# A change to a kernel

A Trainium2 kernel in raw Bass. Each change is traced through the code before it is run; then its result is given, and at the end why.

## The inputs

From the reference program:

~~~python
D_MODEL = 1024
BATCH = 1
SEQ = 512
DEPTH = 1
D_MIX = D_MODEL
D_RWKV = D_MIX // 2
D_S5 = D_MIX - D_RWKV
RWKV_HEAD = 64
N_RWKV_HEADS = D_RWKV // RWKV_HEAD
LORA_W = 64
LORA_A = 64
LORA_G = 128
S5_CH = 16
N_S5_GROUPS = D_S5 // S5_CH
S5_STATE = 64
D_FF = ((8 * D_MODEL // 3 + 255) // 256) * 256
D_SHIFT = 3 * D_RWKV + LORA_W + LORA_A + LORA_G
D_IN = D_SHIFT + D_S5
NORM_EPS = 1e-6
LNX_EPS = 64e-5
DT_MIN = 1e-3
DT_MAX = 1e-1
DEPTH_2 = 2
GROUP_WIDTH = D_MODEL // 2
D_MIX_2 = 3 * GROUP_WIDTH
BLOCK = 128
RMS_EPS = 1e-6
NEG_INF = -1e30
MLA_HEADS = 8
MLA_NOPE_DIM = 64
MLA_ROPE_DIM = 32
MLA_QK_DIM = MLA_NOPE_DIM + MLA_ROPE_DIM
MLA_V_DIM = 64
MLA_Q_LORA = 256
MLA_KV_LORA = 128
ROPE_THETA = 10000.0
CONV_DIM = GROUP_WIDTH
CONV_WIDTH = 3
SWA_HEADS = 8
SWA_KV_HEADS = 2
SWA_GROUP = SWA_HEADS // SWA_KV_HEADS
SWA_HEAD_DIM = 64
SWA_WINDOW = 128
IN_COLS = sum(IN_SPLITS)
_drawn_inputs = setup_inputs
def setup_inputs(seed=0):
    out = dict(first_inputs(seed))
    for name, value in second_inputs(seed + 1).items():
        if name != "x":
            out[name + "_2"] = value
    return out
def setup_inputs(seed=0):
    import zlib
    import numpy as np
    out = dict(_drawn_inputs(seed))
    spreads = {}
    factors = {'b_ada': 2.753,
     'rw_a0': 4.243,
     'rw_lnx_w': 3.896,
     'rw_lnx_b': 8.0,
     's5_a_re': 8.0,
     's5_b_glu': 8.0,
     'norm_g_2': 2.782,
     'mla_q_a_norm_2': 8.0,
     'mla_kv_a_norm_2': 8.0,
     'mla_q_norm_2': 8.0,
     'mla_k_norm_2': 8.0,
     'swa_q_norm_2': 8.0,
     'swa_k_norm_2': 8.0,
     'swa_sinks_2': 4.698}
    for name, (base, spread) in spreads.items():
        noise = np.random.default_rng([zlib.crc32(name.encode()), seed]).standard_normal(out[name].shape)
        drawn = base * np.exp(spread * noise) if base else spread * noise
        out[name] = __import__('jax').numpy.asarray(drawn.astype(out[name].dtype))
    for name, factor in factors.items():
        out[name] = (out[name] * factor).astype(out[name].dtype)
    return out
~~~

## The kernel

This version passes the check below. Parts that the changes do not touch are left out, as marked.

~~~python
import math
import numpy as np
import concourse.bass as bass
from concourse import mybir
from contextlib import ExitStack
F32 = mybir.dt.float32
F32R = mybir.dt.float32r
ALU = mybir.AluOpType
ACT = mybir.ActivationFunctionType
AX = mybir.AxisListType
T = 512
NT = 8
# ... lines 13 to 16 left out
SBUF = 229344
FIRST = [12, 13, 4, 5, 0, 8]
# ... lines 19 to 27 stand in the diff
DECAY = math.exp(-0.5)
PCOLS = {}
def _pcols():
    at = 0
    for name, n in [("b_ada", 48), ("mu", 14), ("w0", 4), ("a0", 4), ("k_k", 4), ("k_a", 4), ("r_k", 4),
# ... lines 33 to 42 left out
CC = {}
# ... lines 44 to 52 left out
EPS6, EPSLN, TENLN2, C1E24, HPI = range(5)
# ... lines 54 to 91 left out
    def inc(self, *events):
        self.n += self.step
        for event in events:
            self.at[event] = self.n
        return self.sem, self.step
SOFAR = "all that was signalled so far"
class Count:
    def then_inc(self, *a, **kw):
        return self
# ... lines 101 to 103 left out
class Plan:
    def __init__(self, nc, d, out):
        self.nc, self.d, self.out = nc, d, out
        self.signals, self.bank, self.order, self.tiles = {}, {}, [], {}
        self.whole = set()
    def s(self, name, step=1):
        if name not in self.signals:
            self.signals[name] = Signal(name, step)
        return self.signals[name]
# ... lines 113 to 131 left out
        self.ada = put("ada", 48)
        self.nst = put("nst", 612)
# ... lines 134 to 138 left out
    def C(self, name):
        s, n = CC[name]
        return self.cst[:, s:s + n]
    def kc(self, i):
        s, _ = CC["k"]
        return self.cst[:, s + i:s + i + 1]
    def pc(self, name, i=0, n=1):
        s, _ = PCOLS[name]
        return self.par[:, s + i:s + i + n]
# ... lines 148 to 155 left out
    def region(self, kb, *shape):
        n = int(np.prod(shape))
        s = int(kb * 256)
        assert s + n <= self.AF, (kb, shape, self.AF)
        a = self.ar[:, s:s + n]
        if len(shape) == 1:
            return a
        names = "abcdef"[:len(shape)]
        return a.rearrange(f"p ({' '.join(names)}) -> p {' '.join(names)}", **{x: y for x, y in zip(names[1:], shape[1:])})
    def wpair(self, u):
        b = u % 2
        return [self.ring2[:, b * 2048 + i * 1024:b * 2048 + i * 1024 + 1024] for i in (0, 1)]
    def wraw(self, u):
        return self.homes[u] if u < EARLY else self.ring[:, u % RING * 1024:u % RING * 1024 + 1024]
    def landed(self, u):
        return self.s(f"e{u}" if u < EARLY else f"w{u % RING}", 16)
    def views(self):
        R = self.region
        self.cact32 = self.nst[:, 8:264].rearrange("p (r c) -> p r c", c=32)
        self.one_sc = self.nst[:, 536:544]
        self.homes = [*(R(4 * i, 1024) for i in range(7)), R(88, 1024), *(R(52 + 4 * i, 1024) for i in range(7)),
                      self.H[:, 6:8, :].rearrange("p a t -> p (a t)")]
        self.omm, self.omk = self.nst[:, 544:558], self.nst[:, 560:564]
        self.GC = self.nst[:, 572:604].rearrange("p (n c) -> p n c", n=4)
        self.r_, self.r2_, self.re_ = self.nst[:, 0:4], self.nst[:, 4:8], self.nst[:, 608:612]
        self.diag = self.nst[:, 8:520].rearrange("p (q t) -> p q t", q=4)
# ... lines 182 to 198 left out
        self.ZB, self.TMP = R(0, 14, 512), R(84, 2, 516)
        self.w2, self.g2 = R(88.125, 512), R(24, 512)
        self.YS, self.GQ = R(92, 4, 512), R(84, 4, 512)
        self.OS, self.OZ = self.YS, R(100, 4, 512)
        self.ZP = [self.pair(108 + 2 * n, 116 + 2 * n) for n in range(4)]
        self.rtmp = R(124, 3, 512)
        self.cols = [R(x, 1024) for x in (34, 34, 100, 104, 100, 104)]
        self.AR, self.B = R(28, 4, 8, 2, 64), R(44, 4, 512)
        self.RK, self.KK, self.VV = ([self.ZB[:, o + n, :] for n in range(4)] for o in (0, 4, 8))
        self.BV = self.RK
        self.M, self.LT, self.KA, self.KR, self.MT = (R(x, 4, 512) for x in (52, 60, 68, 76, 84))
        self.LL, self.PP = self.H[:, 0:4, :], R(68, 4, 512)
# ... lines 211 to 247 left out
class Engine:
    def __init__(self, k, e):
        self.k, self.e, self.passed, self.block, self.begun = k, e, {}, 0, set()
    def wait_ge(self, s, event):
        value = s.n if event is SOFAR else s.at[event] if s.sem is not None else s.at.get(event, 1)
        if self.passed.get(s.name, 0) < value:
            self.passed[s.name] = value
            self.e.wait_ge(s.sem, value)
# ... lines 256 to 262 left out
        for _ in range(n):
# ... lines 264 to 268 left out
    def units(self, n):
        for _ in range(n):
            self.block += 8
            self.whole_done(self.block // 8 - 1)
    def unit(self, u):
# ... lines 274 to 287 left out
        for _ in range(n):
# ... lines 289 to 307 left out
class Tensor(Engine):
# ... lines 309 to 313 left out
    def mm(self, out, lhsT, rhs, start, stop):
        return self.e.matmul(out, lhsT, rhs, start=start, stop=stop, skip_group_check=True)
# ... lines 316 to 324 left out
        bank, emptied = self.free.pop(0)
        for s, event in emptied:
            self.wait_ge(s, event)
        self.k.bank[use] = bank
# ... lines 329 to 347 left out
    def dense(self, tile, keys, rhs, out, each=None, start=True, stop=True):
# ... lines 349 to 382 left out
        self.play(PREP, z=self.in_proj(), p=self.prep(), m=self.s5_matrices(), s=s5)
        self.play(MIX, r=self.rwkv(), s=s5, a=self.ada_columns(), g=self.group_norm(), o=self.begin_outs())
# ... lines 385 to 398 left out
        ps = self.take(("h1", "sums"))
# ... lines 400 to 404 left out
    def ada_units(self, g, rows):
        k = self.k
        for r in rows:
# ... lines 408 to 410 left out
            if r == 0:
                for h in (0, 1):
                    self.take(("col", g, h))
# ... lines 414 to 416 left out
            for h in (0, 1):
                ins = self.mm(k.bank["col", g, h][q:q + 32, :], k.cact32[:, r, :], k.wraw(u)[:, h * 512:h * 512 + 512],
                              r < 4, r >= 4)
            ins.then_inc(*k.s("ada_pe").inc(("unit", u), *([("cols", g)] if r == 7 else [])))
            if r == 7:
                for h in (0, 1):
                    self.give(("col", g, h), (k.s("ada_act"), ("cols", g, h)))
    def ada_sum(self, g):
        k = self.k
        ps = self.take(("ada", g))
        self.wait_ge(k.s("ada_act"), ("cols", g, 1))
        for j in range(8):
            ins = self.mm(ps[:, j:j + 1], k.cols[g][:, j * 128:j * 128 + 128], k.C("ones")[:, 0:1], j == 0, True)
        ins.then_inc(*k.s("cols_pe").inc(g))
        self.give(("ada", g), (k.s("ada"), g))
    def ada_columns(self):
        for g in range(2, 6):
            self.ada_units(g, range(4))
            if g > 2:
                self.ada_sum(g - 1)
            yield
            self.ada_units(g, range(4, 8))
            yield
        self.ada_sum(5)
        yield
    def token_sums(self, name):
        k = self.k
        ps = self.take((name, "sums"))
        self.wait_ge(k.s("norm_acc"), (name, 7))
        for q in range(4):
            ins = self.mm(ps[:, q:q + 1], k.ntmp[name][:, 2, q * 128:q * 128 + 128], k.C("ones")[:, 0:1], q == 0, True)
        ins.then_inc(*k.s("norm_pe").inc((name, "sums")))
    def spread(self, name):
        k = self.k
        ps = self.take((name, "spread"))
        self.wait_ge(k.s("norm_dve"), (name, "diag"))
        for q in range(4):
            ins = self.mm(ps[:, q * 128:q * 128 + 128], k.C("ones"), k.diag[:, q, :], q == 0, True)
# ... lines 455 to 506 left out
    def s5_apply(self):
# ... lines 508 to 523 left out
        for _ in range(1 + 5):
            yield
        for half in range(2):
# ... lines 527 to 541 left out
            ins.then_inc(*pe.inc(("yg", half)))
            for q in qs:
                self.give(("yg", q), (act, ("yg", q)))
            yield
        for _ in range(4):
            yield
        for n in range(4):
            ps = self.take(("glu", n))
            each = [[(act, ("hi", r)), (k.s("s5_dve"), ("lo", r))] for r in range(4)]
            self.dense(("glu", n), [("glu", n, r) for r in range(4)], k.ZP, ps[:, :], each)
            self.give(("glu", n), (act, ("gate", n)))
            yield
        ps = self.take("s5norm")
        for n in range(4):
            self.wait_ge(act, ("sq", n))
            ins = self.mm(ps[:, :], k.C("ones"), k.rtmp[:, n % 2, :], n == 0, n == 3)
            ins.then_inc(*pe.inc(("sq", n)))
        self.give("s5norm", (act, "ln"))
        yield
        yield
    def prep(self):
# ... lines 563 to 794 left out
        ps = self.take((name, n))
# ... lines 796 to 881 left out
        ps = self.take((l, "lsum"))
# ... lines 883 to 890 left out
        ps = self.take((l, "ropet"))
# ... lines 892 to 934 left out
    def heads(self, l):
# ... lines 936 to 963 left out
        def C(h):
            ps = self.take((l, "pv", h))
            r = slice(64 * (h % 2), 64 * (h % 2) + 64)
            self.wait_ge(act, (l, "pt", h, 0))
            self.wait_ge(dve, (l, "pt", h, 2))
            self.wait_ge(k.s("qk_act"), (l, "v", 3))
            for j in range(4):
                ins = self.mm(ps[r, j * 128:512], k.MV[:, j, 64 * h:64 * h + 64],
                              k.PT[h % 2][:, T_AT[j]:T_AT[j] + 512 - 128 * j], j == 0, j == 3)
            ins.then_inc(*pe.inc((l, "pv", h)))
            self.give((l, "pv", h), (dve, (l, "y", h)))
# ... lines 975 to 986 left out
        ps = self.take((self.name, n))
        self.dense((self.name, n), [(self.name, n, r) for r in range(8)], k.Hs, ps[:, :])
# ... lines 989 to 1020 left out
        for _ in range(2):
# ... lines 1022 to 1052 left out
    def windows(self, l):
# ... lines 1054 to 1083 left out
        def C(n):
            ps = self.take((l, "so", n))
            kbs = range(1 if n == 0 else 0, 2)
            self.wait_ge(act, (l, "zt", n, 1, 1))
            if n:
                self.wait_ge(dve, (l, "zt", n, 1, 0))
            self.wait_ge(k.s("rest_act"), (l, "wv", 1))
            for g in range(2):
                for kb in kbs:
                    ins = self.mm(ps[64 * g:64 * g + 64, :], k.SV[:, n - 1 + kb, 64 * g:64 * g + 64],
                                  k.WP[n % 2][:, g, kb, :], kb == kbs[0], kb == 1)
            ins.then_inc(*pe.inc((l, "so", n)))
            self.give((l, "so", n), (act, (l, "so", n)))
# ... lines 1097 to 1105 left out
class Vector(Engine):
    def tt(self, out, a, b, op):
        return self.e.tensor_tensor(out=out, in0=a, in1=b, op=op)
    def ts(self, out, a, s1, op0, s2=None, op1=None):
        if s2 is None:
            return self.e.tensor_scalar(out=out, in0=a, scalar1=s1, scalar2=None, op0=op0)
        return self.e.tensor_scalar(out=out, in0=a, scalar1=s1, scalar2=s2, op0=op0, op1=op1)
    def stt(self, out, a, s, b, op0, op1):
        return self.e.scalar_tensor_tensor(out=out, in0=a, scalar=s, in1=b, op0=op0, op1=op1)
    def cp(self, out, a):
        return self.e.tensor_copy(out, a)
    def low(self, out, src, hi):
        return self.tt(out, src, hi.bitcast(F32), ALU.subtract)
    def unit(self, u):
        k = self.k
        hi, lo = k.wpair(u)
# ... lines 1122 to 1125 left out
    def program(self):
        k = self.k
        D = k.s("dense")
        self.wait_ge(k.s("in0", 16), "par")
        tables = self.s5_tables()
        for _ in range(14):
# ... lines 1132 to 1141 left out
        self.play(PREP, z=self.in_proj(tables), p=self.prep(), s=s5)
        self.play(MIX, r=self.rwkv(), s=s5, a=self.ada_columns(), g=self.group_norm(), o=self.begin_outs())
# ... lines 1144 to 1230 left out
    def norm_two_rows(self):
# ... lines 1232 to 1251 left out
        for r in range(8):
# ... lines 1253 to 1259 left out
            self.stt(x, X, k.pc("ng0", r), k.bank["g", "spread"][:, :], ALU.mult, ALU.mult).then_inc(*dve.inc(("g", "x", r)))
# ... lines 1261 to 1264 left out
    def shift_scale(self, g):
        k = self.k
        ps, a, o = k.bank["ada", g], k.s("ada"), 4 * g
        self.wait_ge(k.s("cols_pe"), g)
        self.tt(k.ada[:, o:o + 4], ps[:, 0:4], k.pc("b_ada", o, 4), ALU.add).then_inc(*a.inc(("shift", g)))
        self.stt(k.one_sc[:, o:o + 4], ps[:, 4:8], 1.0, k.pc("b_ada", 8 + o, 4), ALU.add, ALU.add).then_inc(*a.inc(g))
        self.wait_ge(a, g)
    def ada_read(self, g):
        k = self.k
        o = 8 * g
        self.wait_ge(k.s("cols_pe"), g)
        self.tt(k.ada[:, o:o + 8], k.bank["ada", g][:, 0:8], k.pc("b_ada", o, 8), ALU.add).then_inc(*k.s("ada").inc(g))
    def ada_columns(self):
        for g in range(2, 6):
            self.units(4)
            if g > 2:
                self.ada_read(g - 1)
            yield
            self.units(4)
            yield
        self.ada_read(5)
        yield
    def s5_tables(self):
        k = self.k
        tab, act = k.s("tab"), k.s("tab_act")
        dt, xr, mag, xi, kf, r, sn, cs, den, pr_, cr, ci, t1, t2, t3, t4, cc = k.sm[:17]
        PR, PI = k.PR, k.PI
        c8, s8, m8, u1, u2, u3 = k.sm[18:24]
        are, aim = k.pc("are", 0, 16), k.pc("aim", 0, 16)
        def V(out, a, b, op, *events):
            self.tt(out, a, b, op).then_inc(*tab.inc(*events))
        def S(out, a, s1, o1, s2=None, o2=None, *events):
            self.ts(out, a, s1, o1, s2, o2).then_inc(*tab.inc(*events))
# ... lines 1298 to 1358 left out
        bc = lambda ap, n: ap.unsqueeze(2).broadcast_to((128, 16, n))
        tm = k.region(82, 4, 16, 4)
        for lo, n in ((1, 1), (2, 2), (4, 4)):
# ... lines 1362 to 1383 left out
        for dst, n, p0, p1, a, b, op in (
# ... lines 1385 to 1389 left out
            for g in range(0, 16, 4):
                gs = slice(g, g + 4)
# ... lines 1392 to 1395 left out
                V(t[:, gs], powers(p1), weights(b), ALU.mult)
                self.wait_ge(tab, SOFAR)
                V(dst[:, gs], dst[:, gs], t[:, gs], op, *(["end"] if p1 is PR and g == 12 else []))
                yield
    def turn_tables(self):
        k = self.k
        tab = k.s("tab")
        re, im = k.rot[:, 0], k.rot[:, 1]
        c8, s8, m8 = k.sm[18:21]
        def V(out, a, b, op):
            self.tt(out, a, b, op).then_inc(*tab.inc())
        self.wait_ge(tab, SOFAR)
        self.e.memset(re[:, :, 0], 1.0).then_inc(*tab.inc())
# ... lines 1409 to 1429 stand in the diff
        self.wait_ge(tab, SOFAR)
        self.stt(k.cent, k.C("blk"), -1.0 / 64, k.C("ident"), ALU.mult, ALU.add).then_inc(*tab.inc("cent"))
        self.e.tensor_reduce(out=k.m16, in_=k.C("ident").rearrange("p (q x) -> p x q", x=32), op=ALU.add,
                             axis=AX.X).then_inc(*tab.inc("m16"))
        self.wait_ge(tab, "m16")
        self.tt(k.dk, k.m16[:, 0:16].unsqueeze(1).broadcast_to((128, 8, 16)),
                k.pc("s5d", 0, 8).unsqueeze(2).broadcast_to((128, 8, 16)), ALU.mult).then_inc(*tab.inc("dk"))
    def shifted(self, n):
        k = self.k
        m = Z_ORDER.index(n)
# ... lines 1440 to 1447 left out
    def in_proj(self, tables):
        for n in U_TILES:
            self.blocks(8)
            for _ in range(2):
# ... lines 1452 to 1461 stand in the diff
        act, dve = k.s("s5_act"), k.s("s5_dve")
        S = k.S
        pe = k.s("s5_pe")
        def V(out, a, b, op, *events):
            self.tt(out, a, b, op).then_inc(*dve.inc(*events))
        for _ in range(2 + 2 + 1):
# ... lines 1468 to 1474 left out
        for h in range(2):
            re, im, C, D = half(S[:, 0], h), half(S[:, 1], h), half(k.rot[:, 0], h), half(k.rot[:, 1], h)
# ... lines 1477 to 1494 left out
        for h in range(2):
            re, im, C, D = half(S[:, 0], h), half(S[:, 1], h), half(k.rot[:, 0], h), half(k.rot[:, 1], h)
# ... lines 1497 to 1506 left out
        for _ in range(4 + 2):
# ... lines 1508 to 1515 left out
        for n in range(4):
            self.blocks(4)
            self.wait_ge(act, ("gate", n))
            self.tt(k.OZ[:, n, :], Z[:, n, :], k.OZ[:, n, :], ALU.mult).then_inc(*dve.inc(("oz", n)))
# ... lines 1520 to 1523 left out
        for n in range(4):
            self.stt(k.OS[:, n, :].rearrange("p (j t) -> p t j", t=8), k.OZ[:, n, :].rearrange("p (t j) -> p t j", t=8),
                     k.pc("gain", n), rr, ALU.mult, ALU.mult).then_inc(*dve.inc(("os", n)))
        self.ahead()
        yield
    def prep(self):
# ... lines 1530 to 1533 left out
        for half in range(2):
            W = [(n, k.prep(n)) for n in (2 * half, 2 * half + 1)]
            yield
            for n, (sg, as_, cs, gam, ig, y, q) in W:
# ... lines 1538 to 1548 stand in the diff
                self.wait_ge(pe, ("kk", n))
                self.wait_ge(act, ("ig", n))
                self.ts(cs, k.bank["kk", n][:, :], 2.0 ** 20, ALU.mult, 1e-24 * 2 ** 20, ALU.max).then_inc(*dve.inc(("kk", n)))
            for n, (sg, as_, cs, gam, ig, y, q) in W:
                self.cp(k.GC[:, n, :], gam[:, :, 64]).then_inc(*dve.inc(("gc", n)))
# ... lines 1554 to 1557 left out
                self.stt(y, k.RK[n], k.pc("r_k", n), q, ALU.mult, ALU.mult).then_inc(*dve.inc(("rk", n)))
                self.tt(k.AR[:, n, :, 1, :], v8(k.RK[n]), gam[:, :, 1:65], ALU.mult).then_inc(*dve.inc(("r", n)))
                self.tt(as_, as_, ig, ALU.mult).then_inc(*dve.inc(("w", n)))
            yield
            for n, (sg, as_, cs, gam, ig, y, q) in W:
                self.wait_ge(act, ("z", n))
                self.stt(sg, k.KK[n], k.pc("k_k", n), cs, ALU.mult, ALU.mult).then_inc(*dve.inc(("kn", n)))
# ... lines 1565 to 1613 left out
        before = k.s("gram_pool")
# ... lines 1615 to 1737 left out
        ps = k.bank[l, "lsum"]
# ... lines 1739 to 1743 left out
    def qk(self, l):
# ... lines 1745 to 1749 left out
        bc = lambda ap, n: ap.unsqueeze(2).broadcast_to((128, ap.shape[1], n))
# ... lines 1751 to 1756 left out
        for q in range(4):
            kq, sq = k.KQ[q % 2], k.QSQ[q % 2]
# ... lines 1759 to 1790 left out
    def heads(self, l):
# ... lines 1792 to 1816 left out
        def C(h):
            r = slice(64 * (h % 2), 64 * (h % 2) + 64)
            g = k.G[r, h // 2, :]
            self.wait_ge(pe, (l, "pv", h))
            self.wait_ge(k.s("gate_act"), (l, "g", h // 2))
            self.tt(g, k.bank[l, "pv", h][r, :], g, ALU.mult).then_inc(*dve.inc((l, "y", h)))
# ... lines 1823 to 1856 left out
        for n, _ in enumerate(self.window_norm(l)):
# ... lines 1858 to 1891 left out
    def window_norm(self, l):
        k = self.k
        act, dve = k.s("rest_act"), k.s("rest_dve")
        S = k.LST[:, 168:208].rearrange("p (q h) -> p q h", q=4)
# ... lines 1896 to 1909 left out
    def windows(self, l):
# ... lines 1911 to 1914 left out
        S = k.LST[:, 272:352].rearrange("p (b k h) -> p b k h", b=2, k=5)
# ... lines 1916 to 1957 left out
class Scalar(Engine):
    def af(self, out, a, f, bias=None, scale=1.0, acc=None):
        kw = {} if bias is None else {"bias": bias}
        if acc is not None:
            kw["accum_out"] = acc
        return self.e.activation(out, a, f, scale=scale, **kw)
    def cp(self, out, a):
        return self.e.activation(out, a, ACT.Copy)
    def unit(self, u):
        k = self.k
        hi, _ = k.wpair(u)
# ... lines 1969 to 1977 left out
        for _ in self.s5_tables():
# ... lines 1979 to 1989 left out
        self.play(PREP, z=self.in_proj(), p=self.prep(), m=self.s5_matrices(), s=s5)
        self.play(MIX, r=self.rwkv(), s=s5, a=self.ada_columns(), g=self.group_norm(), o=self.begin_outs())
# ... lines 1992 to 2015 left out
    def square(self, name, r, src, *when, gain=None):
# ... lines 2017 to 2022 left out
        self.af(tmp[:, r % 2, :] if r else tmp[:, 2, :], src, ACT.Square,
                scale=1.0 if gain is None else gain).then_inc(*k.s("norm_sq").inc((name, r)))
# ... lines 2025 to 2048 left out
    def norm_apply(self, name, shift=None):
        k = self.k
        self.norm_root(name, k.r_)
        for r in range(8):
            x = k.ntmp[name][:, r % 2, :]
            self.wait_ge(k.s("norm_dve"), (name, "x", r))
            ins = self.af(k.Hs[r][0], x, ACT.Identity, bias=shift[r]) if shift else self.cp(k.Hs[r][0], x)
            ins.then_inc(*k.s("norm_act").inc((name, "hi", r)))
            yield
    def norm_two_rows(self):
# ... lines 2059 to 2061 left out
        for r in range(8):
            self.wait_ge(k.s("norm_dve"), ("g", "x", r))
            self.cp(k.Hs[r][0], k.ntmp["f"][:, r % 2, :]).then_inc(*k.s("norm_act").inc(("g", "hi", r)))
            yield
    def ada_evict(self, g):
        k = self.k
        self.wait_ge(k.s("ada_pe"), ("cols", g))
        if g == 2:
            self.wait_ge(k.s("s5_pe"), ("yg", 1))
        if g in (1, 4, 5):
            self.wait_ge(k.s("cols_pe"), {1: 0, 4: 2, 5: 3}[g])
        for h in (0, 1):
            self.cp(k.cols[g][:, h * 512:h * 512 + 512], k.bank["col", g, h][:, :]).then_inc(*k.s("ada_act").inc(("cols", g, h)))
    def ada_columns(self):
        self.wait_ge(self.k.s("dense"), ("in", 11))
        for g in range(2, 6):
            self.units(4)
            yield
            self.units(4)
            self.ada_evict(g)
            yield
    def s5_tables(self):
        k = self.k
        tab, act = k.s("tab"), k.s("tab_act")
        dt, xr, mag, xi, kf, r, sn, cs = k.sm[:8]
        cc = k.sm[16]
        self.af(dt, k.pc("ldt", 0, 16), ACT.Exp).then_inc(*act.inc("dt"))
# ... lines 2089 to 2095 left out
    def s5_matrices(self):
        k = self.k
        pe, act = k.s("mat_pe"), k.s("mat_act")
        for b in (0, 1):
            self.wait_ge(pe, ("ks", b))
            self.cp(k.KS[:, 4 * b:4 * b + 4, :].rearrange("p g d -> p (g d)"), k.bank["ks", b][:, :]).then_inc(*act.inc(("ks", b)))
# ... lines 2102 to 2107 left out
    def shifted(self, n):
# ... lines 2109 to 2115 left out
        self.af(k.TMP[:, m % 2, 1:513], k.bank["in", n][:, :], ACT.Copy,
                scale=k.pc("mu", n)).then_inc(*k.s("z_mu").inc(n))
# ... lines 2118 to 2129 left out
    def s5_apply(self):
# ... lines 2131 to 2134 left out
        for _ in range(2 + 1 + 5):
            yield
        for q in range(4):
# ... lines 2138 to 2140 left out
            self.wait_ge(pe, ("yg", q // 2))
            self.cp(k.UG[:, g0:g0 + 15:2, :],
                    k.bank["yg", q][:, :].rearrange("p (g j) -> p g j", g=8)).then_inc(*act.inc(("yg", q)))
# ... lines 2144 to 2150 left out
        for n in range(4):
            self.wait_ge(act, ("z", n))
            self.cp(k.ZP[n][0], k.YS[:, n, :]).then_inc(*act.inc(("hi", n)))
        yield
        self.ahead()
        yield
        for n in range(4):
            self.blocks(4)
            self.wait_ge(k.s("dense"), ("glu", n))
            self.wait_ge(k.s("cols_pe"), 5)
            self.af(k.OZ[:, n, :], k.bank["glu", n][:, :], ACT.Sigmoid,
                    bias=k.pc("bglu", n)).then_inc(*act.inc(("gate", n)))
            if n:
                self.gated_square(n - 1)
            yield
        self.gated_square(3)
        tmp = k.rtmp
        self.wait_ge(pe, ("sq", 3))
# ... lines 2169 to 2174 stand in the diff
            self.wait_ge(dve, ("os", 3))
            self.cp(k.ysp[r][0], k.OS[:, r - 4, :]).then_inc(*k.s("gn_act").inc(("hi", r)))
        yield
    def gated_square(self, n):
        k = self.k
        self.wait_ge(k.s("s5_dve"), ("oz", n))
        if n >= 2:
            self.wait_ge(k.s("s5_pe"), ("sq", n - 2))
        self.af(k.rtmp[:, n % 2, :], k.OZ[:, n, :], ACT.Square).then_inc(*k.s("s5_act").inc(("sq", n)))
    def prep(self):
        k = self.k
        pe, act, dve = k.s("prep_pe"), k.s("prep_act"), k.s("prep_dve")
        v8 = lambda ap: ap.rearrange("p (c t) -> p c t", t=64)
        self.wait_ge(k.s("z"), 13)
        self.af(k.ZB[0:64, 12, :], k.ZB[0:64, 12, :], ACT.Tanh).then_inc(*act.inc("tanh"))
        self.af(k.ZB[:, 13, :], k.ZB[:, 13, :], ACT.Sigmoid).then_inc(*act.inc("gl"))
        for half in range(2):
            W = [(n, k.prep(n)) for n in (2 * half, 2 * half + 1)]
            for n, (sg, as_, cs, gam, ig, y, q) in W:
# ... lines 2194 to 2197 left out
                self.af(y, k.KK[n], ACT.Square, scale=k.pc("k_k", n)).then_inc(*act.inc(("kk", n)))
            for n, (sg, as_, cs, gam, ig, y, q) in W:
                self.wait_ge(pe, ("sg", n))
# ... lines 2201 to 2206 stand in the diff
                self.af(gam[:, :, 1:65], v8(cs), ACT.Exp, scale=-DECAY).then_inc(*act.inc(("g", n)))
                self.af(ig, cs, ACT.Exp, scale=DECAY).then_inc(*act.inc(("ig", n)))
            yield
            for n, (sg, as_, cs, gam, ig, y, q) in W:
                self.wait_ge(dve, ("kk", n))
                self.af(cs, cs, ACT.Ln).then_inc(*act.inc(("ln", n)))
            for n, (sg, as_, cs, gam, ig, y, q) in W:
                self.wait_ge(act, ("ln", n))
                self.af(cs, cs, ACT.Exp, scale=-0.5, bias=k.kc(TENLN2)).then_inc(*act.inc(("z", n)))
# ... lines 2216 to 2218 left out
    def rwkv(self):
        k = self.k
        pe, act = k.s("tok_pe"), k.s("tok_act")
        def token_major(name, p, dst):
            self.wait_ge(pe, (name, p))
            self.cp(dst, k.bank[name, p][:, :]).then_inc(*act.inc((name, p)))
# ... lines 2225 to 2252 left out
        for l in range(5):
            for p in range(4):
                self.wait_ge(pe, ("p", l, p))
                self.cp(k.PP[:, p, :], k.bank["p", l, p][:, :]).then_inc(*act.inc(("p", l, p)))
# ... lines 2257 to 2260 left out
        for p in range(4):
            self.wait_ge(pe, ("mw", p, 0))
            self.wait_ge(k.s("inv_pe"), ("t", 4, 3))
            self.cp(k.MW[:, p, 0:4].rearrange("p h a t -> p (h a t)"),
                    k.bank["mw", p, 0][:, :]).then_inc(*act.inc(("mw", p, 0)))
            yield
        for p in range(4):
# ... lines 2268 to 2275 stand in the diff
            self.wait_ge(act, ("y", c))
            self.af(k.GQ[:, :, c * 64:c * 64 + 64], k.Y_[:, :, c * 64:c * 64 + 64], ACT.Square).then_inc(*act.inc(("sq", c)))
# ... lines 2278 to 2282 left out
    def group_norm(self):
# ... lines 2284 to 2286 left out
        for n in range(4):
            self.wait_ge(pe, ("gate", n))
            self.af(k.G1[n], k.bank["g2", n][:, :], ACT.Copy, scale=k.pc("lnw", n)).then_inc(*act.inc(("g1", n)))
# ... lines 2290 to 2356 left out
    def latents(self, l):
# ... lines 2358 to 2361 left out
        for n in range(3):
# ... lines 2363 to 2365 left out
            self.af(k.L[:, n, :], ps[:, :], ACT.Copy,
                    scale=k.pc(f"qan{l}", n) if n < 2 else k.pc(f"kvan{l}")).then_inc(*act.inc((l, "lat", n)))
# ... lines 2368 to 2373 left out
    def qk(self, l):
# ... lines 2375 to 2378 left out
        def transposes(q):
            for w in range(2):
                self.wait_ge(pe, (l, "t", q, w, 1))
                self.af((k.KT, k.QT)[w][0:96, 4:8, q * 128:q * 128 + 128],
                        k.bank[l, "t", q, w, 1][0:96, :].rearrange("p (h t) -> p h t", h=4), ACT.Copy,
                        scale=k.pc(f"{'kq'[w]}n{l}")[0:96]).then_inc(*act.inc((l, "t", q, w, 1)))
        for q in range(4):
            sq, inv = k.QSQ[q % 2], k.LST[:, 8 + q:9 + q]
# ... lines 2387 to 2411 left out
    def heads(self, l):
# ... lines 2413 to 2416 left out
        def A(h):
# ... lines 2418 to 2421 left out
            for q in (3, 2, 0, 1):
                b, o = S_AT[q]
                n = 128 * (q + 1)
                self.af(k.PB[h % 2][:, P_AT[q]:P_AT[q] + n], k.bank[l, "s", h, b][:, o:o + n], ACT.Exp,
                        bias=nm[:, q:q + 1], scale=sc, acc=rs[:, q:q + 1]).then_inc(*act.inc((l, "exp", h, q)))
# ... lines 2427 to 2492 left out
    def window_norm(self, l):
        k = self.k
        act, dve = k.s("rest_act"), k.s("rest_dve")
        S = k.LST[:, 168:208].rearrange("p (q h) -> p q h", q=4)
# ... lines 2497 to 2506 left out
    def window_t(self, l):
        k = self.k
        pe, act = k.s("win_pe"), k.s("win_act")
        for n in range(5):
            self.wait_ge(pe, (l, "wt", n))
            self.af(k.SQT[n], k.bank[l, "wt", n][:, :], ACT.Copy,
                    scale=k.pc(f"sqn{l}" if n < 4 else f"skn{l}")).then_inc(*act.inc((l, "wt", n)))
    def windows(self, l):
        k = self.k
        pe, act, dve = k.s("win_pe"), k.s("win_act"), k.s("win_dve")
        S = k.LST[:, 272:352].rearrange("p (b k h) -> p b k h", b=2, k=5)
# ... lines 2518 to 2534 left out
        def C(n):
            self.wait_ge(pe, (l, "so", n))
            self.cp(k.SO[:, :, n * 128:n * 128 + 128],
                    k.bank[l, "so", n][:, :].rearrange("p (j q) -> p j q", j=4)).then_inc(*act.inc((l, "so", n)))
# ... lines 2539 to 2547 left out
class Pool(Engine):
    def tt(self, out, a, b, op):
        return self.e.tensor_tensor(out=out, in0=a, in1=b, op=op)
    def ts(self, out, a, s1, op0):
        return self.e.tensor_scalar(out=out, in0=a, scalar1=s1, scalar2=None, op0=op0)
# ... lines 2553 to 2564 left out
        self.play(PREP, s=s5, m=self.s5_matrices())
        self.play(MIX, r=self.rwkv(), s=s5)
# ... lines 2567 to 2573 left out
        for _ in range(2 + 2 + 1 + 5 + 4 + 4 + 4 + 1):
# ... lines 2575 to 2618 left out
        for _ in range(16):
# ... lines 2620 to 2629 left out
        for i, (tb, lo) in enumerate(((cs, 0), (cs, 16), (sn, 0), (sn, 16))):
# ... lines 2631 to 2650 left out
    def qk(self, l):
# ... lines 2652 to 2654 left out
        for q in range(4):
            kq, sq = k.KQ[q % 2], k.QSQ[q % 2]
# ... lines 2657 to 2694 left out
    def dense_rest(self, l):
        k = self.k
        dve, pool = k.s("rest_dve"), k.s("rest_pool")
        for _ in range(10):
            yield
        S = k.LST[:, 168:208].rearrange("p (q h) -> p q h", q=4)
# ... lines 2701 to 2719 left out
    def windows(self, l):
        k = self.k
        S = k.LST[:, 272:352].rearrange("p (b k h) -> p b k h", b=2, k=5)
        for s in range(6):
            if s < 4:
# ... lines 2725 to 2728 left out
                self.tt(Z, Z, S[:, s % 2, 4, :].unsqueeze(2).broadcast_to((128, 8, 256 - lo)), ALU.mult).then_inc(
# ... lines 2730 to 2735 left out
class Sync(Engine):
    def load(self, u):
        k = self.k
        self.e.dma_start(k.wraw(u), k.d["ws"][u, :, :]).then_inc(*k.landed(u).inc(u))
    def unit(self, u):
        if u + RING < UNITS:
            self.wait_ge(self.k.s("w_lo"), u)
            self.load(u + RING)
    def whole_done(self, u):
        if EARLY <= u < UNITS - RING:
            self.wait_ge(self.k.s("ada_pe"), ("unit", u))
            self.load(u + RING)
    def program(self):
        k, d = self.k, self.k.d
        in0 = k.s("in0", 16)
        self.e.dma_start(k.par[:, :], d["par"]).then_inc(*in0.inc("par"))
# ... lines 2752 to 2758 left out
        self.e.dma_start(d["kpad"].rearrange("g c n -> c g n")[:, :, 0:112],
                         k.zero[0:16].unsqueeze(1).broadcast_to((16, 32, 112))).then_inc(*k.s("kpad", 16).inc("zero"))
        self.units(EARLY)
# ... lines 2762 to 2764 left out
        self.wait_ge(k.s("ada_pe"), ("cols", 0))
# ... lines 2766 to 2770 left out
        self.play(PREP, z=self.in_proj(), m=self.s5_matrices(), s=s5)
        self.wait_ge(k.s("prep_pe"), ("as", 3))
        self.e.dma_start(k.g2, d["small"][:, 1, :]).then_inc(*k.s("small", 16).inc(1))
        self.play(MIX, s=s5, a=self.ada_columns(), o=self.begin_outs())
# ... lines 2775 to 2807 left out
    def begin_outs(self):
        for n in range(4):
            self.blocks(4)
            yield
    def ada_columns(self):
        for _ in range(8):
            self.units(4)
            yield
    def s5_apply(self):
        k, d = self.k, self.k.d
        for n in range(4):
            self.wait_ge(k.s("u"), n)
# ... lines 2820 to 2827 left out
        for _ in range(2):
            yield
        self.wait_ge(k.s("kpad", 16), "k")
        self.wait_ge(k.s("s5_pe"), ("e", 1, 1))
# ... lines 2832 to 2835 left out
        for _ in range(5 + 4):
# ... lines 2837 to 2946 left out
def _program(nc):
# ... lines 2948 to 2954 left out
    with ExitStack() as ctx:
# ... lines 2956 to 2965 left out
        def _(e):
            Tensor(k, e).program()
        @block.vector
        def _(e):
            Vector(k, e).program()
        @block.scalar
        def _(e):
            Scalar(k, e).program()
        @block.gpsimd
        def _(e):
            Pool(k, e).program()
        @block.sync
        def _(e):
# ... lines 2979 to 2985 left out
def kernel(**inputs):
# ... lines 2987 to 2989 left out
    order = _program(nc)
# ... lines 2991 to 2996 left out
~~~

## The check

Each version is built for the chip and then run in the instruction-level simulator with its race detector on. The run must end, and the outputs must be finite and agree with the reference within bounds. A version can fail by a data race, a semaphore race, a deadlock, NaN or inf, wrong values, a read of memory that it has not written, or a refusal by the build. The simulator fills memory that was never written with NaN and refuses most reads of bytes that still belong to an earlier tile. The race detector takes semaphore waits and drains, with what follows from them, as order. Queue order serves between TensorE's matmuls and transposes, except in the row-tile case below; on another engine it does not order a compute instruction's write after an earlier compute instruction's read, whatever the distance. It also counts as data races, when nothing orders them, two engines on one PSUM bank and 32-partition quadrant, reads included; two matmuls from different row tiles of one tiling mode into one bank and quadrant; and two Pool instructions in which different Q7 cores both read or both write the same 16 partitions, the cores being counted from each operand's start partition. A wait on an engine's compute instruction covers its earlier compute instructions. Most reads of SBUF or PSUM bytes last written under another tensor's name are refused, padding included.

## Change 1, to the kernel above

~~~diff
--- before.py
+++ after.py
@@ -19,9 +19,9 @@
 Z_ORDER = FIRST + [1, 9, 6, 7, 2, 3, 10, 11]
 ADA = [(0, 1, 2, 3, 8, 9, 10, 11), (4, 5, 6, 7, 12, 13, 14, 15), *(tuple(range(n, n + 8)) for n in (16, 24, 32, 40))]
 U_TILES = [14, 15, 16, 17]
-PREP = "zpzzpz" + "smzpmm" + "szp" + "sszssp" + "sszp" + "szp" + "szp" + "zpss" + "zssp"
-MIX = ("s" + "rrarsrrarrarrrrrra" + "rrrrsrrrraa" + "rrrrarrrra" + "rrrrasrrrrs" + "rrrrsrrrrs" + "rrrrsrrrrs"
-       + "rrrrsrrrr" + "rgrgrrrrrr" + "goooog")
+PREP = "zpzzpz" + "smzpm" + "zmps" + "zpss" + "sszsp" + "szsp" + "szp" + "zp" + "zp"
+MIX = ("rrarrarrrarrrrarr" + "rrrrassrrrra" + "rrrrassrrrra" + "srrrrarrrrs" + "rrrrrrrrs" + "srrrrsrrrrs"
+       + "rrrrsrrrrs" + "rgrgrrrsrrsr" + "ogogoo")
 S_AT = {3: (0, 0), 2: (1, 0), 0: (1, 384), 1: (2, 0)}
 P_AT = {3: 0, 2: 512, 0: 896, 1: 1024}
 T_AT = {0: 0, 1: 512, 3: 896, 2: 1024}
@@ -1409,21 +1409,28 @@
         self.e.memset(im[:, :, 0], 0.0).then_inc(*tab.inc())
         self.cp(re[:, :, 1], c8).then_inc(*tab.inc())
         self.cp(im[:, :, 1], s8).then_inc(*tab.inc())
-        for lo, n in ((1, 1), (2, 2), (4, 4), (8, 8), (16, 16), (32, 31)):
-            bc = lambda ap: ap[:, :, lo].unsqueeze(2).broadcast_to((128, 16, n))
-            t = [k.region(44 + 2 * i, 16, 32)[:, :, 0:n] for i in range(4)]
+        yield
+        for lo, n, gs in ((1, 1, (0, 16)), (2, 2, (0, 16)), (4, 4, (0, 16)), (8, 8, (0, 16)), (16, 16, (0, 16)),
+                          (32, 31, (0, 8)), (32, 31, (8, 16))):
+            g, m = slice(*gs), gs[1] - gs[0]
+            bc = lambda ap: ap[:, g, lo].unsqueeze(2).broadcast_to((128, m, n))
+            x, y = re[:, g, 1:1 + n], im[:, g, 1:1 + n]
+            t = [k.region(48 + i, m, 256 // m)[:, :, 0:n] for i in range(4)]
             self.wait_ge(tab, SOFAR)
-            V(t[0], re[:, :, 1:1 + n], bc(re), ALU.mult)
-            V(t[1], im[:, :, 1:1 + n], bc(im), ALU.mult)
-            V(t[2], re[:, :, 1:1 + n], bc(im), ALU.mult)
-            V(t[3], im[:, :, 1:1 + n], bc(re), ALU.mult)
+            V(t[0], x, bc(re), ALU.mult)
+            V(t[1], y, bc(im), ALU.mult)
+            V(t[2], x, bc(im), ALU.mult)
+            V(t[3], y, bc(re), ALU.mult)
             self.wait_ge(tab, SOFAR)
-            V(re[:, :, lo + 1:lo + 1 + n], t[0], t[1], ALU.subtract)
-            V(im[:, :, lo + 1:lo + 1 + n], t[2], t[3], ALU.add)
+            V(re[:, g, lo + 1:lo + 1 + n], t[0], t[1], ALU.subtract)
+            V(im[:, g, lo + 1:lo + 1 + n], t[2], t[3], ALU.add)
+            if lo >= 4:
+                yield
         self.wait_ge(tab, SOFAR)
         self.cp(k.decay, m8.unsqueeze(2).broadcast_to((128, 16, 64))).then_inc(*tab.inc())
         self.wait_ge(tab, SOFAR)
         self.e.memset(k.decay[:, :, 0], 0.0).then_inc(*tab.inc("rot"))
+        yield
     def extra_tables(self):
         k = self.k
         tab = k.s("tab")
@@ -1452,10 +1459,14 @@
                 next(tables, None)
             yield
         self.extra_tables()
-        self.turn_tables()
+        turns = self.turn_tables()
         for n in Z_ORDER[6:]:
             self.blocks(8)
+            for _ in range(2):
+                next(turns, None)
             self.shifted(n)
+            for _ in range(2):
+                next(turns, None)
             yield
     def s5_apply(self):
         k = self.k
@@ -1538,11 +1549,8 @@
                 self.wait_ge(act, ("sg", n))
                 self.e.tensor_tensor_scan(out=cs, data0=k.C("scan"), data1=sg, initial=0.0,
                                           op0=ALU.mult, op1=ALU.add).then_inc(*dve.inc(("cs", n)))
-                self.wait_ge(act, ("as", n))
-                self.wait_ge(dve, "omk")
-                self.ts(q, as_, k.pc("k_a", n), ALU.mult, k.omk[:, n:n + 1], ALU.add).then_inc(*dve.inc(("q", n)))
+                self.wait_ge(act, ("q", n))
                 self.wait_ge(z, 4 + n)
-                self.wait_ge(dve, ("q", n))
                 self.tt(q, k.KK[n], q, ALU.mult).then_inc(*dve.inc(("k", n)))
             yield
             for n, (sg, as_, cs, gam, ig, y, q) in W:
@@ -2169,6 +2177,7 @@
         self.af(tmp[:, 2, :], k.bank["s5norm"][:, :], ACT.Ln, bias=k.kc(EPS6), scale=1.0 / 512).then_inc(*act.inc("ln"))
         self.wait_ge(act, "ln")
         self.af(tmp[:, 2, :], tmp[:, 2, :], ACT.Exp, scale=-0.5).then_inc(*act.inc("root"))
+        self.af(k.nst[:, 570:571], k.kc(EPS6), ACT.Ln)
         yield
         self.ahead()
         for r in range(4, 8):
@@ -2201,6 +2210,9 @@
                 self.af(sg, k.bank["sg", n][:, :], ACT.Sigmoid, bias=k.pc("w0", n)).then_inc(*act.inc(("sg", n)))
                 self.wait_ge(pe, ("as", n))
                 self.af(as_, k.bank["as", n][:, :], ACT.Sigmoid, bias=k.pc("a0", n)).then_inc(*act.inc(("as", n)))
+                self.wait_ge(act, ("as", n))
+                self.wait_ge(dve, "omk")
+                self.af(q, as_, ACT.Identity, scale=k.pc("k_a", n), bias=k.omk[:, n:n + 1]).then_inc(*act.inc(("q", n)))
             yield
             for n, (sg, as_, cs, gam, ig, y, q) in W:
                 self.wait_ge(dve, ("cs", n))
@@ -2268,8 +2280,6 @@
             yield
         pe, act = k.s("scan_pe"), k.s("scan_act")
         for c in range(8):
-            if c == 7:
-                self.af(k.nst[:, 570:571], k.kc(EPS6), ACT.Ln)
             self.wait_ge(pe, ("y", c))
             self.cp(k.Y_[:, :, c * 64:c * 64 + 64],
                     k.bank["y", c][:, 0:256].rearrange("p (n v) -> p n v", v=64)).then_inc(*act.inc(("y", c)))
~~~

### Trace

1. Diff inventory.
- `PREP`, `MIX`: the interleaving of generators z, p, s, m, r, a, g, o on all engines.
- `turn_tables`: becomes a generator. Scratch moves from `region(44 + 2 * i, 16, 32)` to `region(48 + i, m, 256 // m)`, the last doubling is split by rows, and semaphore `tab` is used.
- Vector `in_proj`: advances `turns` up to four times per late z tile.
- Vector `prep`: the `q` tensor_scalar and its waits on `as`, `omk` and `("q", n)` go. It now waits on `prep_act` `("q", n)`.
- Scalar `s5_apply`: a dummy Ln on `nst[:, 570:571]` is added.
- Scalar `prep`: an Identity activation now writes `q`.
- Scalar `rwkv`: the dummy Ln at `c == 7` is removed.

2. Letter counts. z is 12 before and 12 after, p 10 and 10, m 3 and 3, a 9 and 9, g 4 and 4, o 4 and 4. Old s is 14 in PREP plus 10 in MIX; new s is 10 plus 14, total 24 both times. Old r is 13 + 7·8 = 69; new r is 13 + 7·8 = 69. What stands out is that four s steps moved from before MIX to inside it.

3. `turn_tables` arithmetic. With n = 1, source columns 1:2 give destination 2:3. With lo = 16, n = 16, the destination is 17:33. With lo = 32, n = 31, it is 33:64, once for rows 0:8 and once for 8:16. Scratch is 16×16 or 8×32 floats, 1 KiB each, covering 48 to 52 KiB. Each round waits `tab` SOFAR before reading and before combining, and the next round's wait covers the reuse of `t`. Values are unchanged.

4. Progress of `turns`. Yields: one after the seeds, one each after lo 4, 8, 16, 32a and 32b, and one after "rot": seven. The first late z tile takes four nexts, the second the remaining three, so "rot" is issued in the second of eight tiles. Every piece is emitted.

5. Does the scratch meet `k.B = R(44, 4, 512)`? B spans 44 to 52 KiB, rows 2 and 3 being 48 to 52. Those belong to the second prep half, later than the second late z tile in the letters; the exact writer is left out. Both `turns` and Vector `prep` sit on one engine, but the layout of `k.prep(n)` is not printed. No fault shows here.

6. `q` on Scalar. `scale=k.pc("k_a", n)` and `bias=k.omk[...]` are [128,1] operands, which the Trainium skill's ScalarE page allows, computing scale·in + bias: the same as mult then add. It waits for `("as", n)` and "omk". Vector then waits `act ("q", n)` before `self.tt(q, k.KK[n], q, ALU.mult)`. Since that event comes after `("as", n)` on Scalar, dropping the direct wait on `as` loses no cover. The write to `q` has the previous half's readers as possible hazards; those lines are partly hidden.

7. Dummy Ln. It writes column 570, outside `omk` (560:564) and `GC` (572:604), and only moves where the write occurs. The `diag` view ends at 520. Nothing reads that column in printed lines.

8. Now the moved s steps against the a steps. Which printed waits join them? Scalar `ada_evict`:
`if g == 2: self.wait_ge(k.s("s5_pe"), ("yg", 1))`.
That is reached in Scalar's second a step (`units(4)`, `ada_evict(2)`). Tensor's signal is `ins.then_inc(*pe.inc(("yg", half)))` with half = 1 in `s5_apply`. In Tensor's stream, the position of that matmul relative to the a steps decides.

9. Position of yg 1 among s steps. Pool's phase count is `2 + 2 + 1 + 5 + 4 + 4 + 4 + 1`. Tensor prints `range(1 + 5)` yields, the two halves, `range(4)` yields, four glu yields, then two more. Matched from the back with 24 steps: glu takes 18 to 21 and the norm 22, the four idle yields 14 to 17, so the halves end at step 13 and lie in 10 to 13. Scalar's `range(2 + 1 + 5)` before its `yg` copies agrees, with two further yields in left-out lines. Some yields are unseen, but the printed phases all point the same way.

10. Old order. PREP held 14 s letters, steps 0 to 13, so both yg halves were issued before MIX and before any MIX a. The evict's wait was met by earlier Tensor work.

11. New order. PREP holds 10 s letters, steps 0 to 9: "smzpm" 1, "zmps" 1, "zpss" 2, "sszsp" 3, "szsp" 2, "szp" 1. MIX begins "rrarrarrrarrrrarr", with four a letters and no s. The first MIX s letters are the two in "rrrrassrrrra" (10, 11), then 12 and 13 in the next group. So yg 1 comes after the sixth a or so.

12. Do the engines block each other, or does Tensor run ahead to yg 1? Tensor's a steps run by hand:
- a 1: `ada_units(2, range(4))`.
- a 2: `ada_units(2, range(4, 8))`, signals `("cols", 2)`.
- a 3: `ada_units(3, range(4))`, then `ada_sum(2)`, which does `self.wait_ge(k.s("ada_act"), ("cols", 2, 1))`.
The signal `("cols", 2, 1)` comes from Scalar's copy in `ada_evict(2)`, placed after the wait on yg 1. Scalar stands at yg 1; Tensor stands in its third a step, ahead of yg 1 in its own queue. Neither can move. Even before that, row-1 r steps need Scalar's token copies from `tok_act`.

13. Could the wait be elided? `wait_ge` skips only if `passed` for `s5_pe` already reached that value. Scalar's other waits on later `s5_pe` events (`yg`, `sq`) come in later s steps, so nothing with that value was passed. The event's value comes from `s.at[event]`, recorded across the program, so the wait is real. It was harmless before only because of the 14 s letters.

14. Weighing. The scratch, `q` and Ln edits look sound in the printed lines. The new letter order closes a cycle: Scalar `ada_evict(2)` on `("yg", 1)`, Tensor `ada_sum(2)` on `("cols", 2, 1)`, with Tensor's yg 1 behind it. It would occur on every schedule, early in MIX. The residual doubt is the unseen yield count in Tensor's `s5_apply`. The forecast is a deadlock.

Verdict before the run: it deadlocks (chance of passing: 10 in 100).

### Result

The version deadlocked.

~~~text
DeadlockException: Deadlock detected!
simulate(): machine quiescent with 57 timeline(s) still parked — deadlock:
  core 0 I-11738: parked on SemWait { wait: SyncWait { sync_type: semaphore, id: 136, ant_name: Some("s_s5_pe"), wait_mode: sem_ge_imm, wait_value: Some(6), wait_reg: None }, receive_overhead_ns: 8 }
  core 0 I-1204: parked on SemWait { wait: SyncWait { sync_type: semaphore, id: 117, ant_name: Some("s_ada_act"), wait_mode: sem_ge_imm, wait_value: Some(5), wait_reg: None }, receive_overhead_ns: 29 }
[cut]
~~~

## Trying a fix

Step 12 found the cycle. `s_s5_pe` 6 is Scalar's wait for `("yg", 1)`. `s_ada_act` 5 is `("cols", 2, 0)`, not `ada_sum`'s 6, so Tensor likely stopped earlier, in `take`. The message is cut. The four s steps must precede both the bank reuse and `ada_evict(2)`.

~~~diff
--- before.py
+++ after.py
@@ -21,5 +21,5 @@
 U_TILES = [14, 15, 16, 17]
 PREP = "zpzzpz" + "smzpm" + "zmps" + "zpss" + "sszsp" + "szsp" + "szp" + "zp" + "zp"
-MIX = ("rrarrarrrarrrrarr" + "rrrrassrrrra" + "rrrrassrrrra" + "srrrrarrrrs" + "rrrrrrrrs" + "srrrrsrrrrs"
+MIX = ("ssss" + "rrarrarrrarrrrarr" + "rrrrarrrra" + "rrrrarrrra" + "srrrrarrrrs" + "rrrrrrrrs" + "srrrrsrrrrs"
        + "rrrrsrrrrs" + "rgrgrrrsrrsr" + "ogogoo")
 S_AT = {3: (0, 0), 2: (1, 0), 0: (1, 384), 1: (2, 0)}
~~~

Ten s steps in `PREP` and four at the head of `MIX` put `("yg", 1)` before any a step, so Scalar's wait is met by earlier Tensor work. The letter counts stay at 24 s, 69 r and 9 a, and all a steps still precede the glu steps. The new risk is that `UG` holds its results through three r rows. A fault hidden by the deadlock, such as the writes of `q` on Scalar, may also show. Chance of passing: 72 in 100.

The patched version deadlocked.

~~~text
DeadlockException: Deadlock detected!
simulate(): machine quiescent with 40 timeline(s) still parked — deadlock:
  core 0 I-11885: parked on SemWait { wait: SyncWait { sync_type: semaphore, id: 136, ant_name: Some("s_s5_pe"), wait_mode: sem_ge_imm, wait_value: Some(7), wait_reg: None }, receive_overhead_ns: 8 }
  core 0 I-11887: parked on DeviceAcquire { device: Engine { engine: Activation, component: WAIT_STAGE }, role: OTHER, parts: DeviceParts { mask: 65535, mode: 0 } }
  core 0 I-11889: parked on DeviceAcquire { device: Engine { engine: Activation, component: WAIT_STAGE }, role: OTHER, parts: DeviceParts { mask: 65535, mode: 0 } }
  core 0 I-11891: parked on DeviceAcquire { device: Engine { engine: Activation, component: WAIT_STAGE }, role: OTHER, parts: DeviceParts { mask: 65535, mode: 0 } }
[cut]
~~~

### A second try, on top of the first

The run shows the first cycle gone: value 6 is passed and Scalar stands at `s_s5_pe` 7, a fault that the first one hid. Value 6 is `("yg", 1)`, so 7 is `("sq", 0)`. Scalar waits for it in `gated_square(2)`, inside its step for glu 3. Tensor signals it one s step later, under `s5norm`. Counted from the back of 24 steps, these are s steps 21 and 22. The changed `MIX` puts five r and two g steps between them, where the old one had four r. Tensor likely stops there on work or banks that Scalar must supply; its line is cut. The norm step must follow glu 3 directly. The last s step moves too, since it stood before every g before the change and Scalar waits there for `("os", 3)`.

~~~diff
--- before.py
+++ after.py
@@ -22,5 +22,5 @@
 PREP = "zpzzpz" + "smzpm" + "zmps" + "zpss" + "sszsp" + "szsp" + "szp" + "zp" + "zp"
 MIX = ("ssss" + "rrarrarrrarrrrarr" + "rrrrarrrra" + "rrrrarrrra" + "srrrrarrrrs" + "rrrrrrrrs" + "srrrrsrrrrs"
-       + "rrrrsrrrrs" + "rgrgrrrsrrsr" + "ogogoo")
+       + "rrrrsrrrrsss" + "rgrgrrrrrr" + "ogogoo")
 S_AT = {3: (0, 0), 2: (1, 0), 0: (1, 384), 1: (2, 0)}
 P_AT = {3: 0, 2: 512, 0: 896, 1: 1024}
~~~

Tensor now goes from glu 3 straight to the `s5norm` matmuls and signals `("sq", 0)` without a Scalar r or g step in between. The counts remain 24 s, 69 r and 4 g, and the s steps end before the first g, as they did before the change. The bank rotation shifts again, and the late yields rest on counts from left-out lines. A race on `q` or on reused space could still follow, but the known cycles are closed. Chance of passing: 71 in 100.

The patched version passed the check.

The run confirms both moves together: with `"ssss"` first and `"ss"` after glu 3, the check passes; no chip run was made. The patch cures both cycles by order alone. It gives up the spread of six s steps through `MIX`. Moving the last s step was not tested alone, and where Tensor stopped was guessed. The second try says that the norm step must follow glu 3 directly; that is too strict, since four r steps stood between them before the change and that version passed. Another place to mend is Tensor's `s5norm` loop, whose `("sq", 0)` matmul could be issued between the glu steps; that was not tried.

## Why change 1 failed

The rule comes from the code and the messages: each engine's program is serial, so a wait can be met only if its producer precedes, in its own program, whatever that engine needs, directly or through another engine, from the waiter's work after that wait. Before the change, 14 s letters in `PREP` kept the second `yg` half ahead of all a steps. After it, Scalar waited for that half in `ada_evict(2)`, while Tensor, before it could issue the half, needed what only the copies of `ada_evict(2)` signal.

The second cycle follows the same rule. `rtmp` gives the squares two alternating buffers, so `gated_square(2)` reuses the first and has to wait for Tensor's first norm matmul, one s step later. Four r steps in that gap were harmless before the change; five r and two g steps were not, though the printed part of the message does not show which of them held Tensor.

A chip would hang too (not run); the Trainium skill's page on debugging hangs lists unsatisfiable waits as a cause.

The trace in hindsight. The forecast was right. Steps 8 to 11 decided it: the `yg` wait and the s letters moved behind the a letters.

Step 12 and step 14 put Tensor at the wait of `ada_sum(2)` on `("cols", 2, 1)`: that event has value 6, while the message shows 5, so the stop is likely a bank `take`, at the latest the one that opens `ada_sum(2)`. Whether it lies in the third a step or in an r step before it is not shown. Step 11, "after the sixth a or so": `("yg", 1)` is in s step 13, which comes after the seventh.

Step 9 rested on left-out yields, and step 12's `tok_act` remark was a guess. The trace asked only how s steps meet a steps, so it missed the second cycle, between neighbouring s steps at the end of `MIX`. The patched version passed with the `q` activation and the new scratch in place, so the doubts about these are settled as far as the check goes.

To carry over. When a hand-written interleaving of engine programs is reordered, list every wait that one strand makes on another strand's event, or on a later step of its own strand on another engine, and check that its producer still precedes, in its own engine's program, whatever that engine needs, directly or through another engine, from the waiter's work after that wait, emptied PSUM banks included.
